# A change to a kernel

A Trainium2 kernel in Tile. Each change is traced through the code before it is run; then its result is given, and at the end why.

## The inputs

From the reference program:

~~~python
D_MODEL = 2048
BATCH = 1
SEQ = 256
DEPTH = 1
HY_WIDTH = D_MODEL // 2
ATT_WIDTH = D_MODEL - HY_WIDTH
HY_ORDER = 2
HY_SHORT = 3
HY_EMB = 33
HY_BANDS = (HY_EMB - 1) // 2
HY_FFN = 64
HY_DIRS = 2
HY_TARGET = 1e-2
HY_FAST_DECAY = 0.3
HY_SLOW_DECAY = 1.5
HEAD_DIM = 128
N_HEADS = ATT_WIDTH // HEAD_DIM
N_KV_HEADS = 2
Q_PER_KV = N_HEADS // N_KV_HEADS
KV_WIDTH = N_KV_HEADS * HEAD_DIM
ROPE_THETA = 10000.0
ROPE_AXIS_DIM = HEAD_DIM // 2
GRID_W = 64
Q_BLOCK = 128
IN_WIDTH = (HY_ORDER + 1) * HY_WIDTH + ATT_WIDTH + 2 * KV_WIDTH
N_EXPERTS = 16
EXPERT_FF = 1536
CAPACITY_FACTOR = 2
NORM_EPS = 1e-6
DN_ALPHA = (2 * DEPTH) ** 0.25
DN_BETA = (8 * DEPTH) ** -0.25
kernel_name = "hymba_hyena_gqa_axial_ec_moe_deepnorm"
~~~

The reference program's inputs, by name, type and shape:

~~~text
x: float32 [1, 256, 2048]
w_in: float32 [2048, 4608]
b_in: float32 [4608]
hy_conv_w: float32 [3, 3072]
hy_conv_b: float32 [3072]
hy_ffn_w1: float32 [33, 64]
hy_ffn_b1: float32 [64]
hy_sin_f1: float32 [64]
hy_ffn_w2: float32 [64, 64]
hy_ffn_b2: float32 [64]
hy_sin_f2: float32 [64]
hy_ffn_w3: float32 [64, 4096]
hy_decay: float32 [2, 2, 1024]
hy_skip: float32 [2, 1024]
q_norm: float32 [128]
k_norm: float32 [128]
g_hy: float32 [1024]
g_attn: float32 [1024]
w_out: float32 [2048, 2048]
ln1_g: float32 [2048]
ln1_b: float32 [2048]
w_router: float32 [2048, 16]
b_router: float32 [16]
w_gate: float32 [16, 2048, 1536]
w_up: float32 [16, 2048, 1536]
w_down: float32 [16, 1536, 2048]
ln2_g: float32 [2048]
ln2_b: float32 [2048]
~~~

## The kernel

This version passes the check below. Parts that the changes do not touch are left out, as marked.

~~~python
import itertools
import math
from contextlib import ExitStack
import numpy as np
import concourse.bass as bass
import concourse.tile as tile
from concourse import mybir
F32 = mybir.dt.float32
FR = mybir.dt.float32r
AF = mybir.ActivationFunctionType
ALU = mybir.AluOpType
AX = mybir.AxisListType
D = 2048
L = 256
KD = D // 128
HW = 1024
NCT = HW // 128
NH = 8
E = 16
FF = 1536
CAP = 32
EPS = 1e-6
ALPHA = 2.0 ** 0.25
SLOT = 3072
OUT_CHUNKS = [(0, 384), (384, 384), (768, 384), (1152, 384), (1536, 256), (1792, 256)]
EG = 2
NU = 24
FIRST = [("b", 0), ("b", 1), ("b", 2), ("b", 3), ("d", 0), ("d", 1), ("d", 2), ("d", 3),
         ("a", 0), ("a", 1), ("a", 2), ("c", 0), ("x", 0), ("c", 1), ("c", 2)]
SECOND = [("b", 0, 1), ("b", 1, 1), ("b", 2, 2), ("d", 0, 2), ("d", 2, 2), ("l", 0, 3), ("l", 3, 3)]
CYCLE = [("b", 0, 4), ("d", 0, 4), ("l", 0, 3), ("l", 3, 3)]
CLOSING = [("b", 0, 4), ("d", 0, 4)] + [("m", z, 1) for z in range(4)] + [("b", z, 1) for z in range(4)] + [
    ("d", z, 1) for z in range(3)]
MAGIC = 12582912.0
KL = OUT_CHUNKS[-1][0] // 128
RA = 3
NSPLIT = 4
AHEAD = 2
FSTEP = 3
ROPE_LAG, SOFT_LAG = 3, 2
WARM, HOT1, HOT2 = 3, 4, 14
PI2 = [6.28125, 0.0019350051879882812, 3.0199159819e-07]
def constants():
    i = np.arange(128)
    tau = i + 0.5
    k = np.stack([i, 255 - i])
    th = 2.0 * math.pi * (k + 0.5) / 512.0
    ang = tau[:, None, None] * th[None]
    cf, sf = np.cos(ang), np.sin(ang)
    l = 2 * i[:, None] + np.arange(2)[None]
    al = l[:, :, None] * th[0][None, None]
    fc, fs = np.cos(al), np.sin(al)
    ic = np.cos(ang).transpose(2, 1, 0) / 256.0
    si = np.sin(ang).transpose(2, 1, 0) / 256.0
    f4 = np.float32
    inv = f4(1.0) / (f4(10000.0) ** (np.arange(0, 64, 2, dtype=f4) / f4(64)))
    tok = np.arange(L)
    rang = np.concatenate([(tok // 64).astype(f4)[:, None] * inv, (tok % 64).astype(f4)[:, None] * inv], 1)
    rc, rs = np.cos(rang), np.sin(rang)
    rc2 = np.concatenate([rc, rc], 1).reshape(2, 128, 128).transpose(1, 0, 2)
    rs2 = np.concatenate([-rs, rs], 1).reshape(2, 128, 128).transpose(1, 0, 2)
    t = np.linspace(0.0, 1.0, L, dtype=f4)
    nt = -t[l]
    mix = [cf, sf, fc, fs, ic, si, nt, rc2, rs2]
    mix = np.concatenate([m.reshape(128, -1).astype(f4) for m in mix], 1)
    w = f4(2.0 * math.pi) * np.arange(L, dtype=f4)[:, None] / f4(L)
    f = np.linspace(1e-4, 15, 16, dtype=f4)[None]
    emb = np.concatenate([t[:, None], np.cos(f * w), -np.sin(f * w)], 1).astype(f4)
    embt = emb[l.T.reshape(-1)].T
    sel = np.zeros((128, 16), f4)
    for g in range(4):
        sel[32 * g + np.arange(16), np.arange(16)] = 1.0
    base = np.concatenate([np.eye(128, dtype=f4), sel, np.tile(np.arange(1, 33, dtype=f4), (128, 1)),
                           np.ones((128, 1), f4), np.full((128, 1), ALPHA, f4)], 1)
    return np.ascontiguousarray(mix), np.ascontiguousarray(embt), np.ascontiguousarray(base)
def plan():
    segs = [(u, 1, home, r) for u, (home, r) in enumerate(FIRST)]
    turns = list(SECOND)
    while len(FIRST) + sum(n for _, _, n in turns + CLOSING) < E * NU:
        turns += CYCLE
    u = len(FIRST)
    for home, r, n in turns + CLOSING:
        segs.append((u, n, home, r))
        u += n
    assert u == E * NU
    return segs
def layout(i):
    c = np.ascontiguousarray
    n = {k: np.asarray(v) for k, v in i.items()}
    x = n["x"].reshape(L, D)
    o = {}
    o["mixc"], embt, o["base"] = constants()
    o["xt"] = c(x.T.reshape(KD, 128, L).transpose(1, 0, 2))
    o["xr"] = c(x.reshape(2, 128, D).transpose(1, 0, 2))
    dei = np.concatenate([np.arange(0, 128, 2), np.arange(1, 128, 2)])
    cols = []
    qo, ko, vo = 3 * HW, 3 * HW + 1024, 3 * HW + 1280
    cols += [ko + dei, ko + 128 + dei, vo + np.arange(128), vo + 128 + np.arange(128)]
    cols += [qo + h * 128 + dei for h in range(NH)]
    qkv = np.concatenate(cols)
    hy = np.concatenate([j * HW + ct * 128 + np.arange(128) for ct in range(NCT) for j in range(3)])
    perm = np.concatenate([hy, qkv])
    w = n["w_in"][:, perm].reshape(2, 8, 128, 12, 384)
# ... lines 104 to 106 left out
    for j in range(3):
        s = slice(j * HW, (j + 1) * HW)
        hp[:, :, 5 * j] = n["b_in"][s].reshape(NCT, 128).T
        for m in range(3):
# ... lines 111 to 140 left out
    o["ws"] = np.concatenate([units[u:u + m].transpose(1, 0, 2).reshape(-1) for u, m, _, _ in plan()])
    o["rows"] = c(np.stack([n["ln1_g"], n["ln1_b"], n["ln2_g"], n["ln2_b"]]).reshape(1, 4 * D))
    return o
ORDER = ["mixc", "base", "xt", "xr", "win", "bqkv", "par", "nrm", "ffn", "emb", "w3", "dec", "wo",
         "ws", "rows"]
def body(tc, a, out, upto=None):
    nc = tc.nc
    V, S, G, T, Q = nc.vector, nc.scalar, nc.gpsimd, nc.tensor, nc.sync
    main = ExitStack()
    def bcast(ap, n, off=0):
        return bass.AP(tensor=ap.tensor, offset=ap.offset + off, ap=[[0, 128], [1, n]])
    per = main.enter_context(tc.tile_pool(name="per", bufs=1, side="left"))
    s0, s1 = ExitStack(), ExitStack()
    ring_a = s0.enter_context(tc.tile_pool(name="ra", bufs=RA, side="left"))
    s1b = ExitStack()
    pb = s1b.enter_context(tc.tile_pool(name="pb", bufs=1, side="left"))
    s1a = ExitStack()
    pa = s1a.enter_context(tc.tile_pool(name="pa", bufs=1, side="left"))
    s1h = ExitStack()
    wk = s1h.enter_context(tc.tile_pool(name="wk", bufs=2, side="right"))
    psum = main.enter_context(tc.tile_pool(name="psum", bufs=2, space=bass.MemoryType.PSUM))
    def slot():
        return ring_a.tile([128, SLOT], F32, name="w", tag="w")
    homes = {}
    segs = plan()
    holds = {u + z: k for k, (u, m, _, _) in enumerate(segs) for z in range(m)}
    held = {}
    def source(u, m, c0, cn):
        ws = a["ws"]
        return bass.AP(tensor=ws.tensor, offset=ws.offset + u * 128 * SLOT + c0, ap=[[m * SLOT, 128], [1, cn]])
    def fetch(k):
        u, m, home, r = segs[k]
        if home == "l" and "l" not in homes:
            s0.close()
            homes["l"] = s1.enter_context(tc.tile_pool(name="rl", bufs=1, side="left")).tile(
                [128, 6 * SLOT], F32, name="wl")
        if home == "m" and "m" not in homes:
            s1.close()
            homes["m"] = main.enter_context(tc.tile_pool(name="rm", bufs=1, side="left"))
        if home in ("a", "c", "m"):
            p = ring_a if home == "a" else homes[home]
            w = p.tile([128, SLOT], F32, name="w", tag="w", bufs=4 if home == "m" else None)
        elif home == "x":
            w = homes["x"]
        else:
            w = homes[home][:, r * SLOT:(r + m) * SLOT]
        for z in range(m):
            held[u + z] = w[:, z * SLOT:(z + 1) * SLOT]
        if u + m == E * NU:
            for z in range(2):
                h = SLOT // 2
                Q.dma_start(w[:, z * h:(z + 1) * h], source(u, m, z * h, h))
        else:
            Q.dma_start(w[:, :m * SLOT], source(u, m, 0, m * SLOT))
    def weights(e, z, s):
        u = (e * 3 + z) * 8 + s
        if u not in held:
            fetch(holds[u])
        return held.pop(u)
    def bank(shape, tag="m"):
        return psum.tile(shape, F32, name=tag, tag=tag, bufs=4 if tag == "m" else 2)
    def big(dt=F32):
        return per.tile([128, 4096], dt, name="big", tag="big", bufs=2)
    base = per.tile([128, 178], F32, name="base")
    par = per.tile([128, 456], F32, name="par")
    ident = base[:, 0:128]
    sel = base[:, 128:144]
    iota = base[:, 144:176]
    ones = base[:, 176:177]
    alpha = base[:, 177:178]
    g1, b1 = par[:, 0:16], par[:, 16:32]
    wr = par[:, 32:288].rearrange("p (k e) -> p k e", e=E)
    br = par[:, 288:304]
    g_att = par[:, 304:312]
    hp = par[:, 312:456].rearrange("p (c n) -> p c n", n=18)
    mh = per.tile([128, 8], F32, name="mh")
    V.memset(mh, -0.5)
    nb = per.tile([128, 2, 2], F32, name="nb")
    G.memset(nb, 1.0)
    def rsqrt(o, v, shape):
        G.tensor_tensor(o, v, mh[:, 0:1].to_broadcast(shape) if len(shape) == 2 else
                        mh[:, None, 0:1].to_broadcast(shape), op=ALU.pow)
    warm = wk.tile([128, 512], F32, name="warm", tag="dc", bufs=1)
    G.memset(warm, 0.0)
    pw = bank([128, 512])
    for _ in range(WARM):
        T.matmul(pw, warm[:, :128], warm, start=True, stop=True)
    emb = wk.tile([33, 320], F32, name="emb", tag="w3", bufs=2)
    ffn = wk.tile([128, 68], F32, name="ffn", bufs=1)
    pre = wk.tile([128, 8], F32, name="pre", tag="y", bufs=1)
    V.memset(pre, 0.0)
    S.activation(pre, pre, AF.Sin)
    xh = big(FR).rearrange("p (k t) -> p k t", t=L)
    xl = big(FR).rearrange("p (k t) -> p k t", t=L)
    wt = {}
    def load_win(i):
        wt[i] = []
        for h in range(2):
            t = slot()
            Q.dma_start(t, a["win"][i, h])
            wt[i].append(t)
    def xload(k, n, tag, bufs):
        s = wk.tile([128, 256 * n], F32, name="xs", tag=tag, bufs=bufs)
        Q.dma_start(s, a["xt"][:, k:k + n, :].rearrange("p k t -> p (k t)"))
        dh = xh[:, k:k + n, :].rearrange("p k t -> p (k t)")
        S.activation(dh, s, AF.Copy)
        V.tensor_tensor(xl[:, k:k + n, :].rearrange("p k t -> p (k t)"), s, dh.bitcast(F32), op=ALU.subtract)
    def split(src, n):
        h = pb.tile([128, 768], FR, name="sh", bufs=NSPLIT)
        l = pb.tile([128, 768], FR, name="sl", bufs=NSPLIT)
        S.activation(h[:, :n], src, AF.Copy)
        V.tensor_tensor(l[:, :n], src, h[:, :n].bitcast(F32), op=ALU.subtract)
        return h, l
    w0 = [slot()]
    def wpart(h, q, n):
        Q.dma_start(w0[h][:, q * 768:(q + n) * 768], a["win"][0, h, :, q * 768:(q + n) * 768])
    for u, (tag, bufs) in enumerate([("t1", 1), ("t2", 1), ("gt", 2), ("gt", 2), ("pm", 1), ("t1", 1), ("t2", 1), ("gt", 2)]):
        if u == 4:
            w0.append(slot())
        xload(2 * u, 2, tag, bufs)
        wpart(u // 4, u % 4, 1)
# ... lines 262 to 266 left out
    def wnext(q, n):
        Q.dma_start(w1[0][:, q * 768:(q + n) * 768], a["win"][1, 0, :, q * 768:(q + n) * 768])
    wnext(0, 1)
    Q.dma_start(par, a["par"])
    wnext(1, 1)
    Q.dma_start(base, a["base"])
    mixc = wk.tile([128, 1538], F32, name="mixc", bufs=1)
    Q.dma_start(mixc, a["mixc"][:, 0:1538])
# ... lines 275 to 277 left out
    CF, SF, FC, FS, IC, IS = [tab(n) for n in range(6)]
    NT = mixc[:, 1536:1538]
    h2 = wk.tile([128, 2, 128], FR, name="h2", bufs=1)
    def sine(dst, ps, b, f, n):
        t = wk.tile([128, n], F32, name="sa", tag="hw", bufs=2)
        r = wk.tile([128, n], F32, name="sb", tag="hw", bufs=2)
        for i, p in enumerate(ps):
            V.tensor_scalar(t[:, i * 128:(i + 1) * 128], p, b, f, op0=ALU.add, op1=ALU.mult)
        V.tensor_scalar(r, t, 1.0 / (2.0 * math.pi), MAGIC, op0=ALU.mult, op1=ALU.add)
        V.tensor_scalar(r, r, -MAGIC, None, op0=ALU.add)
        for cst in PI2:
            V.scalar_tensor_tensor(t, r, -cst, t, op0=ALU.mult, op1=ALU.add)
        V.tensor_scalar(t, t, 3.1415925, -3.1415925, op0=ALU.min, op1=ALU.max)
        S.activation(dst, t, AF.Sin)
    def filter_mlp():
        p1 = bank([128, 128])
        for z in range(2):
            T.matmul(p1[64 * z:64 * z + 64, :], emb[:, 256:320], emb[:, 128 * z:128 * z + 128], start=True, stop=True)
        h1 = wk.tile([128, 128], F32, name="h1", tag="dc", bufs=1)
        sine(h1, [p1], ffn[:, 64:65], ffn[:, 65:66], 128)
# ... lines 298 to 301 left out
        for z in range(2):
            zs = slice(64 * z, 64 * z + 64)
            for q in range(2):
                T.matmul(p2[z][64 * q:64 * q + 64, :], ffn[zs, 0:64], h1[zs, :], start=True, stop=True)
        hf = wk.tile([128, 256], F32, name="hf", tag="sqy", bufs=1)
        sine(hf, p2, ffn[:, 66:67], ffn[:, 67:68], 256)
        hr = h2.rearrange("p z l -> p (z l)")
        S.activation(hr, hf, AF.Copy)
        V.tensor_tensor(hr[64:128], hf[64:128], hr[64:128].bitcast(F32), op=ALU.subtract)
        yield
        yield
    tabs = pa.tile([128, 2, 2, 2, 128], F32, name="tabs")
    def rope_tables():
        rcs = wk.tile([128, 2, 2, 128], F32, name="rcs", tag="t2", bufs=1)
        Q.dma_start(rcs.rearrange("p z a b -> p (z a b)"), a["mixc"][:, 1538:2050])
        nrm = wk.tile([128, 512], F32, name="nrm", tag="w3", bufs=2)
        Q.dma_start(nrm, bcast(a["nrm"], 512))
        for m in range(2):
            for z, tb_ in enumerate((rcs[:, 0], rcs[:, 1])):
                gsl = nrm[:, (2 * m + z) * 128:(2 * m + z + 1) * 128]
                G.tensor_tensor(tabs[:, m, z], tb_, gsl[:, None, :].to_broadcast([128, 2, 128]), op=ALU.mult)
    mxh = [p.tile([128, KD // 2, L], FR, name="mxh") for p in (pa, pb)]
    mxl = [p.tile([128, KD // 2, L], FR, name="mxl") for p in (pa, pb)]
    sqa = pa.tile([128, L], F32, name="sqa")
    sqh = pa.tile([128, L], F32, name="sqh")
    rr = per.tile([128, 2, 2], F32, name="rr")
    kT = pa.tile([128, 2, L], F32, name="kT")
    vt = pa.tile([128, 2, 2, 128], F32, name="vt")
    rsq = pa.tile([128, 2, NH], F32, name="rsq")
    nrsq = pa.tile([128, 2, NH], F32, name="nrsq")
    qts = {}
    def units(srcs, n, per_unit, mm):
        todo = [(t, u) for t in srcs for u in range(per_unit)]
        parts = {}
        def prep(i):
            if i < len(todo):
                t, u = todo[i]
                parts[i] = split(t[:, u * n:(u + 1) * n], n)
        for i in range(AHEAD):
            prep(i)
        for i in range(len(todo)):
            prep(i + AHEAD)
            mm(i, *parts.pop(i))
            yield
    def qkv_proj(i, box):
        ts = wt.pop(NCT + i)
        ps = [bank([128, 512], f"ip{t}") for t in range(2)]
        box.extend(ps)
        def mm(kp, h, l):
            for kk in range(2):
                k = 2 * kp + kk
                c = slice(kk * 384, (kk + 1) * 384)
                for t in range(2):
                    ts_ = slice(t * 128, (t + 1) * 128)
                    o = ps[t][:, :384]
                    T.matmul(o, xh[:, k, ts_], h[:, c], start=k == 0, stop=False)
                    T.matmul(o, xl[:, k, ts_], h[:, c], start=False, stop=False)
                    T.matmul(o, xh[:, k, ts_], l[:, c], start=False, stop=k == KD - 1)
        yield from units(ts, 768, 4, mm)
    def qkv_post(i, ps):
        bq = pa.tile([128, 384], F32, name="bq", bufs=1)
        Q.dma_start(bq, bcast(a["bqkv"], 384, i * 384))
        raw = pa.tile([128, 2, 3, 128], F32, name="raw", bufs=1)
        for t in range(2):
            if i < 2:
                vs = slice(256, 384) if i == 0 else slice(0, 128)
                V.tensor_tensor(vt[:, t, i, :], ps[t][:, vs], bq[:, vs], op=ALU.add)
            qs = slice(0, 256) if i == 0 else slice(128, 384) if i == 1 else slice(0, 384)
            n = (qs.stop - qs.start) // 128
            V.tensor_tensor(raw[:, t, :n].rearrange("p h d -> p (h d)"), ps[t][:, qs], bq[:, qs], op=ALU.add)
        ss = pa.tile([128, 2, 3], F32, name="ss", bufs=2)
        for t in range(2):
            for j in range(n):
                jk = pa.tile([128, 128], F32, name="jk", bufs=1)
                S.activation(jk, raw[:, t, j], AF.Square, accum_out=ss[:, t, j:j + 1])
        r = pa.tile([128, 2, 3], F32, name="r", bufs=2)
# ... lines 378 to 386 left out
        for t in range(2):
            ta = pa.tile([128, 3, 128], F32, name="ta", bufs=2)
            tb = pa.tile([128, 3, 128], F32, name="tb", bufs=1)
# ... lines 390 to 403 left out
        for j in range(n):
# ... lines 405 to 409 left out
            else:
                dst = pa.tile([128, L], F32, name="qT", bufs=3)
# ... lines 412 to 423 left out
    def attend(h):
# ... lines 425 to 429 left out
        st = pa.tile([128, 2, 4], F32, name="st", bufs=2)
        V.tensor_reduce(st[:, :, 0], ps, axis=AX.X, op=ALU.max)
        V.tensor_tensor(st[:, :, 1], st[:, :, 0], nrsq[:, :, h], op=ALU.mult)
        p = pa.tile([128, 2, L], F32, name="p", bufs=2)
# ... lines 434 to 441 left out
        pt = bank([128, 2, L])
# ... lines 443 to 445 left out
        pT = pa.tile([128, 2, L], F32, name="pT", bufs=1)
        S.activation(pT, pt, AF.Copy)
        yield True
        po = bank([128, L])
# ... lines 450 to 456 left out
        else:
            sq = pa.tile([128, L], F32, name="sq", bufs=1)
            S.activation(sq, po, AF.Square)
            G.tensor_tensor(sqa, sqa, sq, op=ALU.add)
    def filters(ct):
        gt = wk.tile([128, 2, 2, 2, 128], F32, name="gt", bufs=2)
        gts[ct] = gt
        w3 = wk.tile([128, 512], F32, name="w3", bufs=2)
        Q.dma_start(w3, a["w3"][ct])
        dc = wk.tile([128, 512], F32, name="dc", bufs=1)
        Q.dma_start(dc, bcast(a["dec"], 512, ct * 512))
        S.activation(dc, dc, AF.Abs)
        wh = wk.tile([128, 512], FR, name="wh", tag="hw", bufs=2)
        wl = wk.tile([128, 512], FR, name="wl", tag="hw", bufs=2)
# ... lines 471 to 473 left out
        G.tensor_tensor(wl, w3, wh.bitcast(F32), op=ALU.subtract)
        yield
        pm = wk.tile([128, 2, 2, L], F32, name="pm", bufs=1)
# ... lines 477 to 480 left out
        for z in range(2):
            hw = wk.tile([128, 512], F32, name="hw", bufs=2)
# ... lines 483 to 488 left out
        for z, tb_ in enumerate((FC, FS)):
# ... lines 490 to 494 left out
            ev = wk.tile([128, 2, 128], F32, name="ev", bufs=1)
# ... lines 496 to 503 left out
    def conv(u, cti, o, dcol, y):
        cs = wk.tile([128, 2, 128], F32, name="cs", bufs=2)
# ... lines 506 to 508 left out
        pt = bank([128, 2, 128])
        for z in range(2):
            T.transpose(pt[:, z, :], cs[:, z, :], ident)
        ct = wk.tile([128, 2, 128], F32, name="cst", bufs=2)
# ... lines 513 to 520 left out
        t1 = wk.tile([128, 2, 2, 128], F32, name="t1", bufs=1)
        t2 = wk.tile([128, 2, 2, 128], F32, name="t2", bufs=1)
# ... lines 523 to 541 left out
        def mm(kp, h, l):
            for kk in range(2):
                k = 2 * kp + kk
                for j in range(3):
                    c = slice(kk * 384 + j * 128, kk * 384 + (j + 1) * 128)
                    o = os_[j]
                    T.matmul(o, h[:, c], xh[:, k, :], start=k == 0 and j != 1, stop=False, skip_group_check=True)
                    T.matmul(o, h[:, c], xl[:, k, :], start=False, stop=False, skip_group_check=True)
                    T.matmul(o, l[:, c], xh[:, k, :], start=False, stop=k == KD - 1, skip_group_check=True)
        yield from units(ts, 768, 4, mm)
    def hy_mix(ct, os_):
        us = []
        for j in range(3):
            pd = wk.tile([128, L + 2], F32, name="pd", bufs=2)
# ... lines 556 to 558 left out
            u = wk.tile([128, L], F32, name=f"u{j}", bufs=2)
# ... lines 560 to 563 left out
        y = wk.tile([128, L], F32, name="y", bufs=1)
        yield from conv(us[0], ct, 0, hp[:, ct, 15:16], y)
        V.tensor_tensor(us[1], us[1], y, op=ALU.mult)
        y = wk.tile([128, L], F32, name="y", bufs=1)
        yield from conv(us[1], ct, 1, hp[:, ct, 16:17], y)
        V.tensor_tensor(us[2], us[2], y, op=ALU.mult)
# ... lines 570 to 575 left out
        else:
            sq = wk.tile([128, L], F32, name="sqy", bufs=1)
            G.tensor_tensor(sq, y, y, op=ALU.mult)
            G.tensor_tensor(sqh, sqh, sq, op=ALU.add)
    def token_rms(sq, z):
        pr = bank([128, 2])
        for t in range(2):
            T.matmul(pr[:, t:t + 1], sq[:, t * 128:(t + 1) * 128], ones, start=True, stop=True)
        V.tensor_scalar(rr[:, z], pr, 1.0 / HW, EPS, op0=ALU.mult, op1=ALU.add)
        rsqrt(rr[:, z], rr[:, z], [128, 2])
    gts, done = {}, set()
    side = []
    def tick():
        for g in list(side):
            if next(g, True):
                side.remove(g)
    def first_filters():
        yield
        yield from filter_mlp()
        yield from filters(0)
    for i in range(NCT + 4):
# ... lines 597 to 610 left out
        if i == NCT:
            s1h.close()
            homes["b"] = main.enter_context(tc.tile_pool(name="rb", bufs=1, side="right")).tile(
# ... lines 614 to 620 left out
    gb_ = pa.tile([128, KD, E], F32, name="gb_", tag="raw", bufs=1)
    V.tensor_tensor(gb_, wr, b1[:, :, None].to_broadcast([128, KD, E]), op=ALU.mult)
    gw = wr
    V.tensor_tensor(gw, wr, g1[:, :, None].to_broadcast([128, KD, E]), op=ALU.mult)
    gs = pb.tile([128, 2, E], F32, name="gs")
    V.tensor_reduce(gs[:, 0, :], gw.rearrange("p k e -> p e k"), axis=AX.X, op=ALU.add)
    V.tensor_reduce(gs[:, 1, :], gb_.rearrange("p k e -> p e k"), axis=AX.X, op=ALU.add)
    rb = per.tile([128, 2, E], F32, name="rb")
    def router_consts():
        pc = bank([128, 2, E])
        T.matmul(pc.rearrange("p z e -> p (z e)"), ones.to_broadcast([128, 128]), gs.rearrange("p z e -> p (z e)"),
                 start=True, stop=True)
        V.tensor_copy(rb[:, 0, :], pc[:, 0, :])
        V.tensor_tensor(rb[:, 1, :], pc[:, 1, :], br, op=ALU.add)
    bs = per.tile([128, 2, 8, 6], F32, name="bs")
    pls = []
    def out_proj(half, c0, cn, ps):
        t_ = slot()
        Q.dma_start(t_[:, :8 * cn], a["wo"][half, :, 8 * c0:8 * (c0 + cn)])
        def mm(kp, h, l):
            for kk in range(2):
                k = 2 * kp + kk
                c = slice(kk * cn, (kk + 1) * cn)
                first, last = kp + kk == 0, kp == 3 and kk == 1
                for t in range(2):
                    ts_ = slice(t * 128, (t + 1) * 128)
                    o = ps[t][:, :cn]
                    T.matmul(o, mxh[half][:, k, ts_], h[:, c], start=first, stop=False)
                    T.matmul(o, mxl[half][:, k, ts_], h[:, c], start=False, stop=False)
                    T.matmul(o, mxh[half][:, k, ts_], l[:, c], start=False, stop=last)
        yield from units([t_], 2 * cn, 4, mm)
    def route_chunk(c0, cn):
        for k in range(c0 // 128, (c0 + cn) // 128):
            pt = bank([128, L])
# ... lines 655 to 670 left out
    def route_fold():
        lt = spare[:, 3]
        S.activation(lt, pls[0], AF.Copy)
        yield
        pls.append(bank([128, 2, E]))
        for t in range(2):
            T.matmul(pls[1][:, t, :], lt[:, t * 128:(t + 1) * 128], sel, start=t == 0, stop=False,
                     skip_group_check=True)
    for half in (0, 1):
        for ci, (c0, cn) in enumerate(OUT_CHUNKS):
            if half == 1 and ci == 0:
# ... lines 682 to 685 left out
                homes["d"] = main.enter_context(tc.tile_pool(name="rd", bufs=1, side="right")).tile(
# ... lines 687 to 696 left out
            if half == 0 and ci == 3:
                room = big()
                spare = room[:, SLOT:].rearrange("p (n t) -> p n t", t=L)
                homes["x"] = room[:, :SLOT]
                fetch(12)
            for t in range(2):
                rs_ = res[:, t, c0:c0 + cn]
                V.scalar_tensor_tensor(rs_, ps[t][:, :cn], rr[:, half, t:t + 1], rs_, op0=ALU.mult, op1=ALU.add)
            if half == 1:
                while side:
                    tick()
                side.append(route_chunk(c0, cn) if ci < len(OUT_CHUNKS) - 2 else itertools.chain(
                    route_chunk(c0, cn), route_fold() if ci < len(OUT_CHUNKS) - 1 else ()))
                for q in range(c0 // 256, (c0 + cn) // 256):
                    for t in range(2):
                        V.bn_stats(bs[:, t, q, :], res[:, t, q * 256:(q + 1) * 256])
    while side:
        tick()
    s1b.close()
    pm_ = main.enter_context(tc.tile_pool(name="pm", bufs=1, side="right"))
    homes["c"] = s0.enter_context(tc.tile_pool(name="rc", bufs=3, side="left"))
    def moments(bs, pre=None):
        mv = per.tile([128, 6, 2], F32, name="mv", bufs=2)
        for t in range(2):
            V.bn_aggr(mv[:, 0:2, t], bs[:, t])
        V.tensor_scalar(mv[:, 2], mv[:, 1], EPS, None, op0=ALU.add)
        G.tensor_tensor(mv[:, 3], mv[:, 2], mh[:, 0:2], op=ALU.pow)
        if pre:
            pre(mv)
        V.scalar_tensor_tensor(mv[:, 4], mv[:, 0], -1.0, mv[:, 3], op0=ALU.mult, op1=ALU.mult)
        return mv
    pg = pls[1]
    xn = res
    aff = per.tile([128, 2, E], F32, name="aff")
    def center(mv):
        V.tensor_scalar(mv[:, 5], mv[:, 0], -1.0, None, op0=ALU.mult)
        for t in range(2):
            V.scalar_tensor_tensor(aff[:, t], rb[:, 0], mv[:, 5, t:t + 1], pg[:, t], op0=ALU.mult, op1=ALU.add)
    mv = moments(bs, center)
    for t in range(2):
        V.scalar_tensor_tensor(aff[:, t], aff[:, t], mv[:, 3, t:t + 1], rb[:, 1], op0=ALU.mult, op1=ALU.add)
    sm = per.tile([128, 2, 3], F32, name="sm")
    V.tensor_reduce(sm[:, :, 0], aff, axis=AX.X, op=ALU.max)
    V.tensor_tensor(aff, aff, sm[:, :, 0:1].to_broadcast([128, 2, E]), op=ALU.subtract)
    S.activation(aff, aff, AF.Exp)
    V.tensor_reduce(sm[:, :, 1], aff, axis=AX.X, op=ALU.add)
    V.reciprocal(sm[:, :, 2], sm[:, :, 1])
    V.tensor_tensor(aff, aff, sm[:, :, 2:3].to_broadcast([128, 2, E]), op=ALU.mult)
    for q in range(4):
        for t in range(2):
            cs = slice(q * 512, (q + 1) * 512)
            S.activation(xn[:, t, cs], res[:, t, cs], AF.Identity, bias=mv[:, 4, t:t + 1], scale=mv[:, 3, t:t + 1])
    hot = bank([128, 512], "ip0")
    def warm_up(n, src):
        for _ in range(n):
            T.matmul(hot[:, :256], ident, src, start=True, stop=True)
    warm_up(HOT1, spare[:, (KD - 1) % 3])
    pf = bank([E, L])
    for t in range(2):
        T.transpose(pf[:, t * 128:(t + 1) * 128], aff[:, t, :], ident)
    at = pm_.tile([E, L], F32, name="at", tag="h")
    gtm = pm_.tile([E, L], F32, name="gtm", tag="g4")
    eqm = pm_.tile([E, L], F32, name="eqm", tag="hT")
    cg = pm_.tile([E, L], F32, name="cg", tag="xg")
    ce = pm_.tile([E, L], F32, name="ce", tag="sc", bufs=2)
    m8 = pm_.tile([E, 32], F32, name="m8")
    nq = pm_.tile([E, 1], F32, name="nq")
# ... lines 764 to 771 left out
    V.tensor_tensor_scan(cg, gtm, gtm, 0.0, op0=ALU.add, op1=ALU.bypass)
    V.tensor_tensor_scan(ce, eqm, eqm, nq[:, 0:1], op0=ALU.add, op1=ALU.bypass)
    G.tensor_tensor(cg, cg, gtm, op=ALU.mult)
    V.tensor_tensor(ce, ce, eqm, op=ALU.mult)
    warm_up(HOT2, par[:, :256])
    psl = bank([128, 2, E])
    for t in range(2):
        ts_ = slice(t * 128, (t + 1) * 128)
        T.matmul(psl[:, t, :], cg[:, ts_], ident[:E, :E], start=True, stop=False)
        T.matmul(psl[:, t, :], ce[:, ts_], ident[:E, :E], start=False, stop=True)
    slt = pm_.tile([128, 2, E], F32, name="slt")
    ohs = {}
    def onehot(g, src):
        oh = ohs[g] = pm_.tile([128, 2, EG, CAP], F32, name="oh", bufs=2)
        for t in range(2):
            V.tensor_tensor(oh[:, t], iota[:, None, :].to_broadcast([128, EG, CAP]),
                            src[:, t, EG * g:EG * (g + 1), None].to_broadcast([128, EG, CAP]), op=ALU.is_equal)
    onehot(0, psl)
    V.tensor_copy(slt, psl)
    xgs = {}
    gb = None
    n_exp = E if upto is None else int(upto)
    def gather(g, k):
        if k == 0:
            if g:
                onehot(g, slt)
            xgs[g] = pm_.tile([128, KD, EG * CAP], F32, name="xg", tag="xg")
        xg = xgs[g]
        pt = bank([128, EG * CAP])
        for t in range(2):
            T.matmul(pt, xn[:, t, k * 128:(k + 1) * 128],
                     ohs[g][:, t].rearrange("p e c -> p (e c)"), start=t == 0, stop=t == 1)
        if k % 2:
            S.activation(xg[:, k, :], pt, AF.Identity, bias=b1[:, k:k + 1], scale=g1[:, k:k + 1])
        else:
            V.tensor_scalar(xg[:, k, :], pt, g1[:, k:k + 1], b1[:, k:k + 1], op0=ALU.mult, op1=ALU.add)
    def row_tiles(r0):
        rows = pm_.tile([128, 1024], F32, name="rows")
        for z in range(4):
            S.dma_start(rows[32 * z:32 * z + 1, :1024], a["rows"][:, r0 * D + z * 1024:r0 * D + (z + 1) * 1024])
        def chunk(z, q, tag="m"):
            p = bank([128, 512], tag)
            p0 = 64 * z + 32 * (q // 2)
            T.matmul(p, alpha[p0:p0 + 1, :].to_broadcast([1, 128]), rows[p0:p0 + 1, q % 2 * 512:q % 2 * 512 + 512], start=True, stop=True,
                     tile_position=(p0, 0))
            return p
        return chunk
    accs = []
    def init_acc():
        acc = big().rearrange("p (t d) -> p t d", t=2)
        accs.append(acc)
        chunk = row_tiles(0)
        for q in range(4):
            cs = slice(q * 512, (q + 1) * 512)
            p = chunk(0, q)
            for t in range(2):
                V.tensor_tensor(acc[:, t, cs], xn[:, t, cs], p, op=ALU.mult)
            p = chunk(1, q)
            for t in range(2):
                V.tensor_tensor(acc[:, t, cs], acc[:, t, cs], p, op=ALU.add)
    def proj(e, z, tag, step=None):
        xg = xgs[e // EG]
        c0 = (e % EG) * CAP
        p = bank([128, 512], tag)
        for s in range(8):
            w = weights(e, z, s)
            if step:
                step(s)
            for kk in range(2):
                k = 2 * s + kk
                for j in range(4):
                    T.matmul(p[32 * j:32 * j + 32, :384], xg[:, k, c0:c0 + CAP],
                             w[:, kk * FF + j * 384:kk * FF + (j + 1) * 384], start=k == 0, stop=k == KD - 1)
        return p[:, :384]
    def expert(e):
        step = None
        if e == 0:
            for k in range(2):
                gather(0, k)
            def step(s):
                for k in (2 * s + 2, 2 * s + 3):
                    if k < KD:
                        gather(0, k)
        pg_ = proj(e, 0, "ip0", step)
        h = pm_.tile([128, 384], F32, name="h")
        S.activation(h, pg_, AF.Silu)
        pu_ = proj(e, 1, "ip1")
        V.tensor_tensor(h, h, pu_, op=ALU.mult)
        g4 = pm_.tile([128, 2, 4, CAP], F32, name="g4", bufs=1)
        pt = bank([128, L])
        for t in range(2):
            V.tensor_scalar(g4[:, t], ohs[e // EG][:, t, e % EG, None, :].to_broadcast([128, 4, CAP]), aff[:, t, e:e + 1], None,
                            op0=ALU.mult)
            T.transpose(pt[:, t * 128:(t + 1) * 128], g4[:, t].rearrange("p q c -> p (q c)"), ident)
        sc = pm_.tile([128, L], F32, name="sc", bufs=2)
        S.activation(sc, pt, AF.Copy)
        if e == 0:
            init_acc()
        pt = bank([128, 3, 128])
        for c in range(3):
            T.transpose(pt[:, c, :], h[:, c * 128:(c + 1) * 128], ident)
        hT = pm_.tile([128, 3, 128], F32, name="hT")
        S.activation(hT, pt, AF.Copy)
        acc = accs[0]
        last = e == n_exp - 1
        if last:
            rw.append(homes["m"].tile([128, D], FR, name="rw", bufs=1))
            S.activation(rw[0][0:34], st[0:34], AF.Copy)
            V.tensor_tensor(rw[0][32:34], st[32:34], rw[0][32:34].bitcast(F32), op=ALU.subtract)
        for n in range(8):
            w = weights(e, 2, n)
            pieces = [(0, 128), (128, 256)] if last and n == 7 else [(0, 256)]
            for a0, a1 in pieces:
                wp = w[:, 12 * a0:12 * a1].rearrange("p (b c) -> p b c", b=12)
                py = bank([128, L])[:, :a1 - a0]
                for c in range(3):
                    for j in range(4):
                        T.matmul(py[32 * j:32 * j + 32, :], hT[:, c, 32 * j:32 * j + 32], wp[:, 3 * j + c, :],
                                 start=c == 0, stop=c == 2)
                ys = pm_.tile([128, L], F32, name="ys", bufs=2)[:, :a1 - a0]
                S.activation(ys, py, AF.Copy)
                po = bank([128, 2, L])[:, :, :a1 - a0]
                ds_ = slice(n * 256 + a0, n * 256 + a1)
                for t in range(2):
                    T.matmul(po[:, t, :], sc[:, t * 128:(t + 1) * 128], ys, start=True, stop=True)
                V.tensor_tensor(acc[:, :, ds_], acc[:, :, ds_], po, op=ALU.add)
                if last:
                    for t in range(2):
                        V.bn_stats(bs2[:, t, n + (a0 > 0), :], acc[:, t, ds_])
                    if a1 < 256 or n < 7:
                        V.tensor_tensor(acc[:, :, ds_], acc[:, :, ds_], gb[:, None, ds_].to_broadcast([128, 2, a1 - a0]),
                                        op=ALU.mult)
            if e % EG == EG - 1 and e + 1 < E:
                for k in (2 * n, 2 * n + 1):
                    gather(e // EG + 1, k)
    rw = []
    for e in range(n_exp):
        if e == n_exp - 1:
            room = big().rearrange("p (z d) -> p z d", d=D)
            st, gb = room[:, 0], room[:, 1]
            G.memset(st, 0.0)
            for p0, r0, rn in ((0, 2, 2), (2, 2, 1), (32, 2, 2)):
                Q.dma_start(st[p0:p0 + rn, :], a["rows"].rearrange("o (r d) -> (o r) d", d=D)[r0:r0 + rn, :])
            for q in range(4):
                p = bank([128, 512])
                T.matmul(p, ident[0:2, 0:1].to_broadcast([2, 128]), st[0:2, q * 512:(q + 1) * 512], start=True, stop=True)
                S.activation(gb[:, q * 512:(q + 1) * 512], p, AF.Copy)
            nb = pm_.tile([128, 2, 34], F32, name="nb", tag="oh", bufs=2)
            V.memset(nb, 0.0)
            V.memset(nb[:, :, 1:34:32], 1.0)
            bs2 = pm_.tile([128, 2, 9, 6], F32, name="bs2")
        expert(e)
    acc = accs[0]
    mv = moments(bs2)
    V.tensor_tensor(acc[:, :, D - 128:], acc[:, :, D - 128:], gb[:, None, D - 128:].to_broadcast([128, 2, 128]),
                    op=ALU.mult)
    nh = pm_.tile([128, 2], FR, name="nh")
    V.tensor_copy(nh, mv[:, 4])
    V.tensor_copy(nb[:, :, 0:33:32], nh.bitcast(F32)[:, :, None].to_broadcast([128, 2, 2]))
    V.tensor_tensor(nb[:, :, 2], mv[:, 4], nh.bitcast(F32), op=ALU.subtract)
    lead = pm_.tile([34, 2, 128], FR, name="lead2", tag="h")
    pt = bank([34, 2, 128], "ip1")
    for t in range(2):
        T.transpose(pt[:, t, :], nb[:, t, :], ident)
    V.tensor_copy(lead, pt)
    for t in range(2):
        for q in range(4):
            cs = slice(q * 512, (q + 1) * 512)
            p = bank([128, 512])
            T.matmul(p, lead[:, t, :], rw[0][0:34, cs], start=True, stop=True)
            V.scalar_tensor_tensor(acc[:, t, cs], acc[:, t, cs], mv[:, 3, t:t + 1], p, op0=ALU.mult, op1=ALU.add)
            Q.dma_start(out.rearrange("b (t p) d -> p (b t) d", p=128)[:, t, cs], acc[:, t, cs])
    main.close()
def _close(*st):
    for s in st:
        s.close()
def kernel(**inputs):
    import concourse.bacc as _bacc
    from concourse.bass_utils import run_bass_kernel_spmd as _run
    lay = layout(inputs)
    nc = _bacc.Bacc("TRN2", target_bir_lowering=False, num_devices=1, dynamic_dma_scratch_size=1024)
    arrays, aps = {}, {}
    for name in ORDER:
        v = lay[name]
        arrays[f"in_{name}_dram"] = v
        aps[name] = nc.dram_tensor(f"in_{name}_dram", v.shape, mybir.dt.from_np(v.dtype), kind="ExternalInput").ap()
    out = nc.dram_tensor("out_0_dram", (1, L, D), F32, kind="ExternalOutput").ap()
    with tile.TileContext(nc) as tc:
        body(tc, aps, out)
    r = _run(nc, [arrays], core_ids=[0])
    return r.results[0]["out_0_dram"]
~~~

## The check

Each version is built for the chip and then run in the instruction-level simulator with its race detector on. The run must end, and the outputs must be finite and agree with the reference within bounds. A version can fail by a data race, a semaphore race, a deadlock, NaN or inf, wrong values, a read of memory that it has not written, or a refusal by the build. The simulator fills memory that was never written with NaN and refuses most reads of bytes that still belong to an earlier tile. Tile gives a tile its slot at its first write; tiles of one tag take their slots in the order in which the code first writes them, while other ready work may be reordered; a deadlock over slots is found when the kernel is built.

## Change 1, to the kernel above

~~~diff
--- before.py
+++ after.py
@@ -7,6 +7,7 @@
 from concourse import mybir
 F32 = mybir.dt.float32
 FR = mybir.dt.float32r
+U32 = mybir.dt.uint32
 AF = mybir.ActivationFunctionType
 ALU = mybir.AluOpType
 AX = mybir.AxisListType
@@ -71,7 +72,9 @@
     for g in range(4):
         sel[32 * g + np.arange(16), np.arange(16)] = 1.0
     base = np.concatenate([np.eye(128, dtype=f4), sel, np.tile(np.arange(1, 33, dtype=f4), (128, 1)),
-                           np.ones((128, 1), f4), np.full((128, 1), ALPHA, f4)], 1)
+                           np.ones((128, 1), f4), np.full((128, 1), ALPHA, f4), np.tile(np.eye(32, dtype=f4), (4, 4)),
+                           4 * i[:, None].astype(f4), 4 * (i[:, None] + 128).astype(f4),
+                           (i[:, None] // 32).astype(f4), (i[:, None] // 32 == np.arange(4)).astype(f4)], 1)
     return np.ascontiguousarray(mix), np.ascontiguousarray(embt), np.ascontiguousarray(base)
 def plan():
     segs = [(u, 1, home, r) for u, (home, r) in enumerate(FIRST)]
@@ -164,7 +167,7 @@
     homes = {}
     segs = plan()
     holds = {u + z: k for k, (u, m, _, _) in enumerate(segs) for z in range(m)}
-    held = {}
+    held, queued = {}, []
     def source(u, m, c0, cn):
         ws = a["ws"]
         return bass.AP(tensor=ws.tensor, offset=ws.offset + u * 128 * SLOT + c0, ap=[[m * SLOT, 128], [1, cn]])
@@ -189,7 +192,7 @@
         if u + m == E * NU:
             for z in range(2):
                 h = SLOT // 2
-                Q.dma_start(w[:, z * h:(z + 1) * h], source(u, m, z * h, h))
+                queued.append(Q.dma_start(w[:, z * h:(z + 1) * h], source(u, m, z * h, h)).ins)
         else:
             Q.dma_start(w[:, :m * SLOT], source(u, m, 0, m * SLOT))
     def weights(e, z, s):
@@ -201,13 +204,16 @@
         return psum.tile(shape, F32, name=tag, tag=tag, bufs=4 if tag == "m" else 2)
     def big(dt=F32):
         return per.tile([128, 4096], dt, name="big", tag="big", bufs=2)
-    base = per.tile([128, 178], F32, name="base")
+    base = per.tile([128, 313], F32, name="base")
     par = per.tile([128, 456], F32, name="par")
     ident = base[:, 0:128]
     sel = base[:, 128:144]
     iota = base[:, 144:176]
     ones = base[:, 176:177]
     alpha = base[:, 177:178]
+    fold = base[:, 178:306]
+    rowno, quarter = base[:, 306:308], base[:, 308:309]
+    within = base[:, 309:313]
     g1, b1 = par[:, 0:16], par[:, 16:32]
     wr = par[:, 32:288].rearrange("p (k e) -> p k e", e=E)
     br = par[:, 288:304]
@@ -857,14 +863,16 @@
         S.activation(h, pg_, AF.Silu)
         pu_ = proj(e, 1, "ip1")
         V.tensor_tensor(h, h, pu_, op=ALU.mult)
-        g4 = pm_.tile([128, 2, 4, CAP], F32, name="g4", bufs=1)
-        pt = bank([128, L])
-        for t in range(2):
-            V.tensor_scalar(g4[:, t], ohs[e // EG][:, t, e % EG, None, :].to_broadcast([128, 4, CAP]), aff[:, t, e:e + 1], None,
-                            op0=ALU.mult)
-            T.transpose(pt[:, t * 128:(t + 1) * 128], g4[:, t].rearrange("p q c -> p (q c)"), ident)
-        sc = pm_.tile([128, L], F32, name="sc", bufs=2)
-        S.activation(sc, pt, AF.Copy)
+        last = e == n_exp - 1
+        if not last:
+            g4 = pm_.tile([128, 2, 4, CAP], F32, name="g4", bufs=1)
+            pt = bank([128, L])
+            for t in range(2):
+                V.tensor_scalar(g4[:, t], ohs[e // EG][:, t, e % EG, None, :].to_broadcast([128, 4, CAP]), aff[:, t, e:e + 1],
+                                None, op0=ALU.mult)
+                T.transpose(pt[:, t * 128:(t + 1) * 128], g4[:, t].rearrange("p q c -> p (q c)"), ident)
+            sc = pm_.tile([128, L], F32, name="sc", bufs=2)
+            S.activation(sc, pt, AF.Copy)
         if e == 0:
             init_acc()
         pt = bank([128, 3, 128])
@@ -873,11 +881,20 @@
         hT = pm_.tile([128, 3, 128], F32, name="hT")
         S.activation(hT, pt, AF.Copy)
         acc = accs[0]
-        last = e == n_exp - 1
-        if last:
-            rw.append(homes["m"].tile([128, D], FR, name="rw", bufs=1))
-            S.activation(rw[0][0:34], st[0:34], AF.Copy)
-            V.tensor_tensor(rw[0][32:34], st[32:34], rw[0][32:34].bitcast(F32), op=ALU.subtract)
+        waiting = []
+        def place():
+            n, a0, a1, ys = waiting.pop()
+            if last:
+                q = n // 2
+                c0 = n % 2 * 256
+                T.matmul(rest.pc[32 * q:32 * q + 32, c0 + a0:c0 + a1], fold[:, 0:32], ys, start=False, stop=a1 == 256,
+                         skip_group_check=True)
+                return
+            po = bank([128, 2, L])
+            ds_ = slice(n * 256, (n + 1) * 256)
+            for t in range(2):
+                T.matmul(po[:, t, :], sc[:, t * 128:(t + 1) * 128], ys, start=True, stop=True)
+            V.tensor_tensor(acc[:, :, ds_], acc[:, :, ds_], po, op=ALU.add)
         for n in range(8):
             w = weights(e, 2, n)
             pieces = [(0, 128), (128, 256)] if last and n == 7 else [(0, 256)]
@@ -888,59 +905,105 @@
                     for j in range(4):
                         T.matmul(py[32 * j:32 * j + 32, :], hT[:, c, 32 * j:32 * j + 32], wp[:, 3 * j + c, :],
                                  start=c == 0, stop=c == 2)
+                if waiting:
+                    place()
                 ys = pm_.tile([128, L], F32, name="ys", bufs=2)[:, :a1 - a0]
-                S.activation(ys, py, AF.Copy)
-                po = bank([128, 2, L])[:, :, :a1 - a0]
-                ds_ = slice(n * 256 + a0, n * 256 + a1)
-                for t in range(2):
-                    T.matmul(po[:, t, :], sc[:, t * 128:(t + 1) * 128], ys, start=True, stop=True)
-                V.tensor_tensor(acc[:, :, ds_], acc[:, :, ds_], po, op=ALU.add)
                 if last:
-                    for t in range(2):
-                        V.bn_stats(bs2[:, t, n + (a0 > 0), :], acc[:, t, ds_])
-                    if a1 < 256 or n < 7:
-                        V.tensor_tensor(acc[:, :, ds_], acc[:, :, ds_], gb[:, None, ds_].to_broadcast([128, 2, a1 - a0]),
-                                        op=ALU.mult)
+                    S.activation(ys, py, AF.Copy, scale=rest.gate)
+                else:
+                    S.activation(ys, py, AF.Copy)
+                waiting.append((n, a0, a1, ys))
             if e % EG == EG - 1 and e + 1 < E:
                 for k in (2 * n, 2 * n + 1):
                     gather(e // EG + 1, k)
-    rw = []
+        place()
+    class rest:
+        pc = gate = idx = gw = None
+    def settle(e):
+        acc = accs[0]
+        oh = ohs[e // EG]
+        room = big().rearrange("p (z d) -> p z d", d=D)
+        st, gb = room[:, 0], room[:, 1]
+        Q.dma_start(st[0:2, :], a["rows"].rearrange("o (r d) -> (o r) d", d=D)[2:4, :])
+        for q in range(4):
+            p = bank([128, 512])
+            T.matmul(p, ident[0:2, 0:1].to_broadcast([2, 128]), st[0:2, q * 512:(q + 1) * 512], start=True, stop=True)
+            S.activation(gb[:, q * 512:(q + 1) * 512], p, AF.Copy)
+        rest.gw = pm_.tile([128, 2, 512], F32, name="gq", tag="rows")
+        for z in range(2):
+            p = bank([128, 512])
+            for q in range(4):
+                T.matmul(p[32 * q:32 * q + 32, :], ident[0:2, z:z + 1].to_broadcast([2, 32]),
+                         st[0:2, q * 512:(q + 1) * 512], start=True, stop=True)
+            S.activation(rest.gw[:, z], p, AF.Copy)
+        oh4 = pm_.tile([128, 2, 4, CAP], F32, name="oh4", tag="sc", bufs=2)
+        tg = pm_.tile([128, 2, 2], F32, name="tg")
+        V.tensor_copy(tg[:, :, 0], rowno)
+        V.tensor_copy(tg[:, :, 1], aff[:, :, e])
+        pi = bank([128, 2])
+        for t in range(2):
+            V.tensor_copy(oh4[:, t], oh[:, t, e % EG, None, :].to_broadcast([128, 4, CAP]))
+            T.matmul(pi, oh4[:, t].rearrange("p q c -> p (q c)"), tg[:, t], start=t == 0, stop=t == 1)
+        rest.gate = pm_.tile([128, 1], F32, name="gate")
+        V.tensor_copy(rest.gate, pi[:, 1:2])
+        rest.idx = pm_.tile([128, 1], U32, name="idx")
+        V.tensor_tensor(rest.idx, pi[:, 0:1], quarter, op=ALU.add)
+        rest.pc = bank([128, 512], "ip0")
+        for t in range(2):
+            for q in range(4):
+                T.matmul(rest.pc[32 * q:32 * q + 32, :], oh[:, t, e % EG, :], acc[:, t, q * 512:(q + 1) * 512],
+                         start=t == 0, stop=False, skip_group_check=True)
+        for n in range(8):
+            ds_ = slice(n * 256, (n + 1) * 256)
+            for t in range(2):
+                V.bn_stats(bs[:, t, n, :], acc[:, t, ds_])
+        for n in range(4):
+            ds_ = slice(n * 512, (n + 1) * 512)
+            V.tensor_tensor(acc[:, :, ds_], acc[:, :, ds_], gb[:, None, ds_].to_broadcast([128, 2, 512]), op=ALU.mult)
+        mv = moments(bs)
+        nb = pm_.tile([128, 2, 2], F32, name="nb2")
+        V.memset(nb[:, :, 1], 1.0)
+        V.tensor_copy(nb[:, :, 0], mv[:, 4])
+        lead = pm_.tile([2, 2, 128], F32, name="lead2", tag="g4")
+        pt = bank([2, 2, 128])
+        for t in range(2):
+            T.transpose(pt[:, t, :], nb[:, t, :], ident)
+        V.tensor_copy(lead, pt)
+        for t in range(2):
+            for q in range(4):
+                cs = slice(q * 512, (q + 1) * 512)
+                p = bank([128, 512])
+                T.matmul(p, lead[:, t, :], st[0:2, cs], start=True, stop=True)
+                V.scalar_tensor_tensor(acc[:, t, cs], acc[:, t, cs], mv[:, 3, t:t + 1], p, op0=ALU.mult, op1=ALU.add)
     for e in range(n_exp):
         if e == n_exp - 1:
-            room = big().rearrange("p (z d) -> p z d", d=D)
-            st, gb = room[:, 0], room[:, 1]
-            G.memset(st, 0.0)
-            for p0, r0, rn in ((0, 2, 2), (2, 2, 1), (32, 2, 2)):
-                Q.dma_start(st[p0:p0 + rn, :], a["rows"].rearrange("o (r d) -> (o r) d", d=D)[r0:r0 + rn, :])
-            for q in range(4):
-                p = bank([128, 512])
-                T.matmul(p, ident[0:2, 0:1].to_broadcast([2, 128]), st[0:2, q * 512:(q + 1) * 512], start=True, stop=True)
-                S.activation(gb[:, q * 512:(q + 1) * 512], p, AF.Copy)
-            nb = pm_.tile([128, 2, 34], F32, name="nb", tag="oh", bufs=2)
-            V.memset(nb, 0.0)
-            V.memset(nb[:, :, 1:34:32], 1.0)
-            bs2 = pm_.tile([128, 2, 9, 6], F32, name="bs2")
+            settle(e)
         expert(e)
-    acc = accs[0]
-    mv = moments(bs2)
-    V.tensor_tensor(acc[:, :, D - 128:], acc[:, :, D - 128:], gb[:, None, D - 128:].to_broadcast([128, 2, 128]),
-                    op=ALU.mult)
-    nh = pm_.tile([128, 2], FR, name="nh")
-    V.tensor_copy(nh, mv[:, 4])
-    V.tensor_copy(nb[:, :, 0:33:32], nh.bitcast(F32)[:, :, None].to_broadcast([128, 2, 2]))
-    V.tensor_tensor(nb[:, :, 2], mv[:, 4], nh.bitcast(F32), op=ALU.subtract)
-    lead = pm_.tile([34, 2, 128], FR, name="lead2", tag="h")
-    pt = bank([34, 2, 128], "ip1")
-    for t in range(2):
-        T.transpose(pt[:, t, :], nb[:, t, :], ident)
-    V.tensor_copy(lead, pt)
-    for t in range(2):
-        for q in range(4):
-            cs = slice(q * 512, (q + 1) * 512)
-            p = bank([128, 512])
-            T.matmul(p, lead[:, t, :], rw[0][0:34, cs], start=True, stop=True)
-            V.scalar_tensor_tensor(acc[:, t, cs], acc[:, t, cs], mv[:, 3, t:t + 1], p, op0=ALU.mult, op1=ALU.add)
-            Q.dma_start(out.rearrange("b (t p) d -> p (b t) d", p=128)[:, t, cs], acc[:, t, cs])
+    full = []
+    with tc.issue_after(queued[-1]):
+        for t in range(2):
+            full.append(Q.dma_start(out.rearrange("b (t p) d -> p (b t) d", p=128)[:, t, :], accs[0][:, t, :]).ins)
+    pc = rest.pc
+    s3 = pm_.tile([128, 2, 6], F32, name="s3")
+    V.bn_stats(s3[:, 0], pc[:, :384])
+    V.bn_stats(s3[:, 1], pc[:, 384:])
+    ps3 = bank([128, 4, 12], "ip1")
+    s4 = pm_.tile([128, 4, 12], F32, name="s4")
+    V.tensor_tensor(s4, s3.rearrange("p a b -> p (a b)")[:, None, :].to_broadcast([128, 4, 12]),
+                    within[:, :, None].to_broadcast([128, 4, 12]), op=ALU.mult)
+    T.matmul(ps3.rearrange("p q s -> p (q s)"), fold, s4.rearrange("p q s -> p (q s)"), start=True, stop=True)
+    mc = pm_.tile([128, 4], F32, name="mc")
+    V.bn_aggr(mc[:, 0:2], ps3.rearrange("p q (a b) -> p (q a) b", b=6))
+    V.tensor_scalar(mc[:, 2:3], mc[:, 1:2], EPS, None, op0=ALU.add)
+    G.tensor_tensor(mc[:, 3:4], mc[:, 2:3], mh[:, 0:1], op=ALU.pow)
+    yc = pm_.tile([128, 512], F32, name="yc", tag="xg")
+    V.scalar_tensor_tensor(yc, pc, mc[:, 0:1], rest.gw[:, 0], op0=ALU.subtract, op1=ALU.mult)
+    V.scalar_tensor_tensor(yc, yc, mc[:, 3:4], rest.gw[:, 1], op0=ALU.mult, op1=ALU.add)
+    put = G.indirect_dma_start(out.rearrange("b l (q d) -> (b l q) d", d=512),
+                               bass.IndirectOffsetOnAxis(ap=rest.idx, axis=0), yc, None)
+    for ins in full:
+        tc.add_manual_dep(put.ins, ins.name, mybir.DependencyInfo(mybir.DependencyClass.Sync, mybir.DependencyReason.DATA),
+                          reason="rows of all tokens land first")
     main.close()
 def _close(*st):
     for s in st:
~~~

### Trace

1. The hunks in order.
- `U32` is added.
- `base` gains `fold` (columns 178:306), `rowno` (4·i, 4·(i+128)), `quarter` (i//32) and `within`.
- `queued` is added, and the last weight unit's two DMAs are appended to it.
- `base` becomes [128, 313], with the new slices.
- `g4`, `sc` and their `m` bank are skipped for the last expert.
- `rw` is removed. `place()` defers each scatter by one piece; for the last expert it accumulates into `rest.pc` (tag `ip0`).
- `settle` is new. It touches `big`, the tags `rows`, `sc`, `g4`, `m`, `ip0`, and `bs`, and normalises `acc` in place.
- The tail stores all rows, normalises `pc` (`ps3` on tag `ip1`, `yc` on tag `xg`) and scatters 128 quarter rows to `out`.

2. Constants. The columns sum to 178+128+2+1+4 = 313, which matches the tile. `fold[p, m]` is 1 where p%32 == m%32. Token t·128+p, quarter q, is row 4·token+q of `(b l q) d`, which is `rowno` plus `quarter`. The largest index is 1023, in a view of 1024 rows.

3. Deferred `place()`, e < 15. At n=0 `waiting` is empty and `ys`0 is written. At n=1, `py`1 is filled, then `place` reads `ys`0, then `ys`1 is written. At n=7 it reads `ys`6, and the trailing `place()` reads `ys`7. At most two `ys` tiles are live against `bufs=2`. Tag `m` holds `py`(n) while `po`(n-1) is written; that is two of four slots, and the `gather` banks follow once `ys`(n) is traced.

4. Tag `ip0`, `bufs=2`. Can `rest.pc`, live until the tail, starve `proj(15, 0, "ip0")`? The order of first writes is `pg_`13, `pg_`14, `rest.pc`, `pg_`15. `rest.pc` needs the slot of `pg_`13 and `pg_`15 needs that of `pg_`14; each is freed by its Silu. On `ip1`, `ps3` follows `pu_`15 and takes the slot of `pu_`14. No cycle forms.

5. The single-slot SBUF tags.
- `gq` follows `rows`, last read in `init_acc` at e=0; both take 4096 bytes a partition.
- `oh4` (1024 bytes) follows `sc`14 in a two-slot tag, and expert 15 allocates no `sc`.
- `lead2` follows `g4`14, whose readers are the transposes of expert 14.
- `yc` follows `xgs[7]`, last read by `proj(15, 1)`.
- `room` follows the same `big` tiles as before.
The removed `nb` on tag `oh` only frees a slot. `rw` (8192 bytes) is gone and the new untagged tiles total a few hundred bytes. `base` grows by 540 bytes; the total cannot be formed, since pool lines are left out.

6. Written before read? `G.memset(st, 0.0)` is removed. The three remaining readers use `st[0:2]`, which the DMA of rows 2:4 writes in full. `gb` is written in four pieces over 2048 columns. `tg[:, :, 0]`, `tg[:, :, 1]`, `nb[:, :, 0]` and `nb[:, :, 1]` are all written. `bs` is rewritten for t 0..1, n 0..7 before `moments(bs)`. `ohs[7]` comes from `gather(7, 0)` in expert 13, and no later `oh` tile is allocated. The removed blocks carry no hand-written waits.

7. Gathering `acc` into `rest.pc`. For t=0, q=0..3 each matmul has `start=True` on partitions 32q:32q+32. The Trainium skill, "PSUM — Partial Sum Buffer", states that such a matmul clears the bits only in the quadrants it writes, so the four groups are independent. At t=1 all 512 columns accumulate. `pg_`15 starts in another bank and leaves these bits set. These matmuls read `acc` before the traced `V.tensor_tensor(acc, acc, gb)` overwrites it, and Tile orders that pair.

8. `place()` for e=15. n=0 gives q=0, columns 0:256; n=3 gives q=1, columns 256:512; n=7 gives q=3, columns 256:384 and then 384:512. Global column n·256 equals q·512+c0, the layout of step 7. `fold[:, 0:32]` sums the four partial blocks j for slot c, each scaled by `rest.gate`. `gate[32q+c]` is `aff` of the token in slot c for every q, taken from `pi[:, 1]`. The values agree with the old `sc` path.

9. The group flags of `rest.pc`. `stop=a1 == 256` is true at n=0, and n=1 then writes the same quadrant with `start=False`. Does the early stop turn the add into an overwrite? The same page states that the last flag has no observable effect and that bits stay set until the next first matmul, so n=1 adds. All these matmuls carry `skip_group_check=True`. At n=7 the piece 256:384 never receives a stop, and `bn_stats` reads it with default arguments; how the check treats a reader of such a group is not shown.

10. Dense rows. `acc·g·rstd + lead.T@st` with `lead` = (−mean·rstd, 1) and `st` = (g, b) gives (acc−mean)·rstd·g + b. `V.tensor_copy(lead, pt)` reads two partitions of one bank. The result is final for tokens that expert 15 did not choose.

11. Chosen rows. `s3` holds statistics of 384 and 128 columns per partition. `s4` masks by `within`, and `fold` moves all four quarters of slot c to every partition with p%32 == c. `bn_aggr` then merges eight groups of unequal count. The passing tail merged nine groups with widths 256 and 128 inside one aggregate, which shows unequal counts weighted correctly for this input; 384 is a new width whose limit the Trainium skill does not say. Each VectorE instruction here takes at most one PSUM tensor input. `yc` = (pc−mean)·g·rstd + b, with `rest.gw[:, z]` holding quarter q of row z in quadrant q.

12. The scatter's indices. Are they unique? An empty slot would give index 0+q and overwrite token 0. The capacity is 2·256/16 = 32 = `CAP`, and expert choice fills 32 slots with distinct tokens; the slot numbering is partly left out (lines 764 to 771). With full slots the 128 indices are distinct. `rest.idx` is an fp32 sum below 2^24 converted to uint32 in SBUF. The DMA is issued from GpSimd with SBUF source and no cast.

13. Two writers of `out`. Do the `full` stores and `put` race? The Trainium skill, "DMA: Bandwidth & Descriptors", states that completion is not ordered by queue, so a wait is needed. The loop `tc.add_manual_dep(put.ins, ins.name, ...Sync...)` adds an edge between `put` and each store, and Tile also tracks both as writes to `out` in trace order. The reason string and `issue_after`'s form (edge from the later instruction to the earlier) fit `put` waiting on the stores. `queued[-1]` exists, since the last segment is fetched in expert 15, and no store is a prerequisite of it.

14. Weighing. No slot cycle, unwritten read or wrong index follows from the printed lines. The riskiest new access is the indirect write over rows that the `full` stores also write, closed by the `add_manual_dep` loop with `Sync`. Next come the open group flags of step 9 and possible refusal of the indirect call. The forecast is a pass.

Verdict before the run: it passes the check (chance of passing: 66 in 100).

### Result

The version passed the check. It also gave the right result on a Trainium2 chip.

## Why change 1 passed

A near version failed with a data race:

~~~text
PsumBankConflict: PSUM bank conflict (core 0): PE WRITE(ip1_10284) and the earlier PE WRITE(ip1_10284) both use PSUM bank 6, partitions 0-31, and nothing orders them: the earlier instruction is PE instruction #6730 and engine PE is only synchronized with PE instructions through #6729. PSUM collision: two Tensor Engine matmuls from different row tiles (stationary operands at SBUF partitions 0 and 32, tiling mode 32x128) write the same PSUM bank quadrant (partitions 0-127 and 0-127) without ordering. The PE array runs different row tiles of one tiling mode concurrently; on trn2 this is NRT error 1004 (PSUM_COLLISION) at 4 or more fp32 columns per matmul and silently wrong sums at 1-2 columns.
[cut]
~~~

From that version to this one:

~~~diff
--- before.py
+++ after.py
@@ -75,5 +75,5 @@
                            np.ones((128, 1), f4), np.full((128, 1), ALPHA, f4), np.tile(np.eye(32, dtype=f4), (4, 4)),
                            4 * i[:, None].astype(f4), 4 * (i[:, None] + 128).astype(f4),
-                           (i[:, None] // 32).astype(f4)], 1)
+                           (i[:, None] // 32).astype(f4), (i[:, None] // 32 == np.arange(4)).astype(f4)], 1)
     return np.ascontiguousarray(mix), np.ascontiguousarray(embt), np.ascontiguousarray(base)
 def plan():
@@ -205,5 +205,5 @@
     def big(dt=F32):
         return per.tile([128, 4096], dt, name="big", tag="big", bufs=2)
-    base = per.tile([128, 309], F32, name="base")
+    base = per.tile([128, 313], F32, name="base")
     par = per.tile([128, 456], F32, name="par")
     ident = base[:, 0:128]
@@ -214,4 +214,5 @@
     fold = base[:, 178:306]
     rowno, quarter = base[:, 306:308], base[:, 308:309]
+    within = base[:, 309:313]
     g1, b1 = par[:, 0:16], par[:, 16:32]
     wr = par[:, 32:288].rearrange("p (k e) -> p k e", e=E)
@@ -988,7 +989,8 @@
     V.bn_stats(s3[:, 1], pc[:, 384:])
     ps3 = bank([128, 4, 12], "ip1")
-    for q in range(4):
-        T.matmul(ps3[:, q, :], fold[32 * q:32 * q + 32, :], s3[32 * q:32 * q + 32].rearrange("p a b -> p (a b)"),
-                 start=True, stop=True, tile_position=(32 * q, 0))
+    s4 = pm_.tile([128, 4, 12], F32, name="s4")
+    V.tensor_tensor(s4, s3.rearrange("p a b -> p (a b)")[:, None, :].to_broadcast([128, 4, 12]),
+                    within[:, :, None].to_broadcast([128, 4, 12]), op=ALU.mult)
+    T.matmul(ps3.rearrange("p q s -> p (q s)"), fold, s4.rearrange("p q s -> p (q s)"), start=True, stop=True)
     mc = pm_.tile([128, 4], F32, name="mc")
     V.bn_aggr(mc[:, 0:2], ps3.rearrange("p q (a b) -> p (q a) b", b=6))
~~~

The most fragile place was the fold of per-quarter statistics into `ps3`. The near version used four matmuls, `T.matmul(ps3[:, q, :], fold[32 * q:32 * q + 32, :], ..., tile_position=(32 * q, 0))`, each from a different row tile and each writing partitions 0-127 of one bank. The message names that: two PE writes to `ip1_10284`, bank 6, stationary operands at partitions 0 and 32, unordered; `fold[0:32, :]` and `fold[32:64, :]` start at those partitions, so these are q=0 and q=1. The rule comes from the message and from the Trainium skill, "PSUM — Partial Sum Buffer", which states that different row tiles may not write one bank at the same time and that such writes raise error 1004 from four fp32 columns up. Each matmul wrote 12 columns.

This version masks first: `s4` is `s3` times `within`, so partition p keeps its 12 values only in block p//32. One matmul, `T.matmul(ps3.rearrange("p q s -> p (q s)"), fold, s4...)`, contracts over all 128 partitions into 48 columns, leaving no second row tile in the bank.

The row-tiled `chunk` matmuls stand in the passing kernel; each call takes its own `bank([128, 512], tag)`. The matmuls into `rest.pc` and those filling `rest.gw` all read from partition 0 and differ only in column tile. The version gave the right result on a chip.

The trace in hindsight. The pass followed from steps 4 to 13. Step 11 confirmed the values of the masked fold but did not see that the single matmul avoids a row-tile bank collision; step 14 ranked the `out` writers first. Step 13's "form (edge from the later instruction to the earlier) fit" was a guess about argument order, and its claim that Tile itself orders both writers of `out` is not shown by the printed lines; step 12 rested on left-out slot numbering. The result settles, for these inputs, the unstopped piece 256:384 (step 9), the 384-wide `bn_stats` (step 11), the indices (step 12) and the indirect call's acceptance; the race detector reported nothing on `out`.

To carry over. When a change adds matmuls whose operands start at different SBUF partitions (0, 32, 64, 96), check whether they write the same PSUM bank and quadrant; queue order on TensorE does not separate different row tiles of one tiling mode. One full-height matmul over a masked operand, or a separate PSUM tile per row tile, closes the hazard.
